# A change to a kernel

A Trainium2 kernel in raw Bass. Each change is traced through the code before it is run; then its result is given, and at the end why.

## The inputs

From the reference program:

~~~python
D_MODEL = 2048
BATCH = 1
SEQ = 256
DEPTH = 2
GRID_W = 64
CTX_LEN = 256
HD = 64
H_A = 8
D_A = H_A * HD
H_B = 12
HKV_B = 4
D_B = H_B * HD
KV_B = HKV_B * HD
H_C = 6
NOPE_C = 128
ROPE_DIM = 64
QK_C = NOPE_C + ROPE_DIM
V_C = 128
D_C = H_C * V_C
Q_LORA = 768
KV_LORA = 512
D_MIX = D_A + D_B + D_C
N_IN = 3 * D_A + D_B + 2 * KV_B + Q_LORA + KV_LORA + ROPE_DIM + D_MIX
NA_ROWS = 8
NA_COLS = 16
SW_WINDOW = 128
SW_BLOCK = 128
Q_BLOCK = 128
ROPE_BASE = 10000.0
ADA_SCALE = 0.5
EPS = 1e-6
NEG_INF = -1e30
DEPTH_2 = 1
MEM_LEN = 256
SG_CHUNK = 128
SG_GROUPS = 8
SG_WIDTH = D_MODEL // 2
SG_GROUP_DIM = SG_WIDTH // SG_GROUPS
GLA_HEADS = 4
GLA_DK = D_MODEL // 2
GLA_DV = D_MODEL
GLA_HEAD_K = GLA_DK // GLA_HEADS
GLA_HEAD_V = GLA_DV // GLA_HEADS
GLA_GATE_RANK = 16
GLA_TAU = 16.0
GLA_CHUNK = 64
GLA_LOG_DECAY_MIN = -1.0
XA_HEADS = 4
XA_HEAD_DIM = 128
XA_WIDTH = XA_HEADS * XA_HEAD_DIM
D_FF = 5632
CONV_WIDTH = 3
_drawn_inputs = setup_inputs
def setup_inputs(seed=0):
    out = dict(first_inputs(seed))
    for name, value in second_inputs(seed + 1).items():
        if name != "x":
            out[name + "_2"] = value
    return out
def setup_inputs(seed=0):
    import zlib
    import numpy as np
    out = dict(_drawn_inputs(seed))
    spreads = {}
    factors = {'norm_w': 8.0,
     'b_ada': 8.0,
     'qn_a': 8.0,
     'kn_a': 8.0,
     'rpb_a': 8.0,
     'qn_b': 8.0,
     'kn_b': 8.0,
     'sink_b': 8.0,
     'qa_norm': 8.0,
     'kva_norm': 8.0,
     'w_qb': 2.855,
     'qn_c': 8.0,
     'kn_c': 8.0,
     'sg_ln_b_2': 64.0,
     'ffn_conv_b_2': 31.608,
     'pre_norm_mix_2': 7.51,
     'sg_ln_g_2': 8.0,
     'sg_b_2': 8.0,
     'gla_w_gate2_2': 8.0,
     'gla_b_gate_2': 24.45,
     'gla_norm_g_2': 8.0,
     'post_norm_mix_2': 8.0,
     'pre_norm_xa_2': 8.0,
     'mem_norm_g_2': 8.0,
     'post_norm_xa_2': 8.0,
     'pre_norm_ffn_2': 8.0,
     'post_norm_ffn_2': 8.0}
    for name, (base, spread) in spreads.items():
        noise = np.random.default_rng([zlib.crc32(name.encode()), seed]).standard_normal(out[name].shape)
        drawn = base * np.exp(spread * noise) if base else spread * noise
        out[name] = __import__('jax').numpy.asarray(drawn.astype(out[name].dtype))
    for name, factor in factors.items():
        out[name] = (out[name] * factor).astype(out[name].dtype)
    return out
~~~

## The kernel

This version passes the check below. Parts that the changes do not touch are left out, as marked.

~~~python
from contextlib import ExitStack
import concourse.bass as bass
from concourse import mybir
F32 = mybir.dt.float32
F32R = mybir.dt.float32r
I32 = mybir.dt.int32
ACT = mybir.ActivationFunctionType
ALU = mybir.AluOpType
AX_X = mybir.AxisListType.X
P = 128
D = 2048
KT = D // P
# ... lines 13 to 15 left out
HD = 64
H_A, H_B, HKV_B, H_C = 8, 12, 4, 6
# ... lines 18 to 24 left out
SC64 = HD ** -0.5
# ... lines 26 to 36 left out
C_ID, C_FLIP, C_COS, C_SIN, C_MA, C_MB, C_TRI, C_BLK, C_SGM = (
# ... lines 38 to 56 left out
class Link:
# ... lines 58 to 63 left out
    def flat(self):
        self.n, self.k = self.n + self.k, 0
    def begin(self, i, start, per):
        self.off = i * per - start * per
    def end(self, iters, per):
        assert self.k == per, (self.k, per)
        self.n, self.k, self.off = self.n + iters * per, 0, 0
def run(eng, n, body, peel=0, link=None, per=0):
    def one(i):
        if link:
            link.flat()
        body(i)
        if link:
            link.flat()
    first, peel = (peel, peel) if peel >= 0 else (0, -peel)
    for i in range(min(first, n)):
        one(i)
    left = n - peel
    if left == 1:
        one(peel)
    elif left > 1:
        if link:
            link.flat()
        with eng.Fori(peel, n) as i:
            if link:
                link.begin(i, peel, per)
            body(i)
        if link:
            link.end(left, per)
def build(nc, A, out, xs):
    ds = bass.ds
    ctx = ExitStack()
    with ctx:
# ... lines 97 to 107 left out
        CN = place("consts", C_N)
        VT = place("vec_t", 116)
        BAT = place("b_ada_t", 96)
        HG = place("head_gain", 16)
        SCT = place("silu_c_t", 32).rearrange("p (s k) -> p k s", s=2)
        SC4 = place("silu_c_split", 64, F32R).rearrange("p (k x) -> p k x", k=KT)
        ADA = place("ada_t", LAYERS * 96).rearrange("p (l f s) -> p l f s", l=LAYERS, s=2)
        AMUL = place("norm_mul", 32).rearrange("p (s k) -> p s k", s=2)
# ... lines 116 to 122 left out
        RI = place("head_rinv", 4 * 35).rearrange("p (t n) -> p t n", t=4)
        SQC = place("c_sums", 8).rearrange("p (t n) -> p t n", t=4)
        RC = place("c_rinv", 8).rearrange("p (t n) -> p t n", t=4)
        NM = place("neg_max", 2)
        SUM = place("exp_sum", 2)
# ... lines 128 to 137 left out
        F = place("f_arena", 24832)
# ... lines 139 to 159 left out
        STQ = F[:, E0 + 6144:E0 + 6656].rearrange("p (t n) -> p t n", t=4)
        STK = F[:, E0 + 6656:E0 + 7168].rearrange("p (t n) -> p t n", t=4)
        QTA, KTA = F[:, E0 + 7168:E0 + 7680], F[:, E0 + 7680:E0 + 8192]
        STB = F[:, E0:E0 + 2048].rearrange("p (j t n) -> p j t n", j=4, t=4)
# ... lines 164 to 177 left out
        ident = CN[:, C_ID:C_ID + P]
        ones = F[:, E0 + 1024:E0 + 1024 + P]
        PS = ctx.enter_context(nc.psum_tensor("ps", [P, 8, NB], F32))
# ... lines 181 to 212 left out
        for l in range(LAYERS):
# ... lines 214 to 220 left out
            phase(f"c{l}", H_C, blk("P", A["w_qb"][l], 3, 2, 0, QK_C) + blk("P", A["w_kvb"][l], 2, 2, 0, 2 * NOPE))
# ... lines 222 to 259 left out
        SQ1 = [32 + sum(W1T[:b]) for b in range(9)]
        acc("win0", [4] * 8)
        acc("kpe0", [1])
        acc("c0", [4] * H_C)
# ... lines 264 to 267 left out
        acc("c1", [4] * H_C)
# ... lines 269 to 276 left out
        def acc_at(name, b, per=1, sub=0):
            if isinstance(b, int):
                return AC[name][b * per + sub]
            f1, d1, p1 = AC[name][per + sub]
            f2, d2, p2 = AC[name][2 * per + sub] if 2 * per + sub < len(AC[name]) else (None,) * 3
# ... lines 282 to 284 left out
        def need_free(st, ti):
            f, _, (pf, pt) = st
            if isinstance(pf, int) and pf + pt == 0:
# ... lines 288 to 316 left out
        UN, un = {}, [0]
        def units(name, n):
            UN[name] = un[0]
            un[0] += n
        for l in range(LAYERS):
# ... lines 322 to 324 left out
            units(f"c{l}", H_C * T)
# ... lines 326 to 333 left out
        stage_ready, qk_tr, qk_ready = sem("stage_ready"), sem("qk_tr"), sem("qk_ready")
        s_done, max_ready, exp_done = sem("s_done"), sem("max_ready"), sem("exp_done")
        t_done, pt_ready, o_done, o_evac = sem("t_done"), sem("pt_ready"), sem("o_done"), sem("o_evac")
# ... lines 337 to 389 left out
        CVT = F[:, 7168:7520].rearrange("p (w f) -> p w f", w=4)
# ... lines 391 to 395 left out
        def _(sp):
            for name in order:
                ph = PH[name]
                def body(i, ph=ph):
                    for j, (kind, kts, cols, src) in enumerate(ph.src):
# ... lines 401 to 411 left out
                        elif isinstance(i, int) and i == 0:
# ... lines 413 to 424 left out
                run(sp, ph.iters, body, peel=1)
# ... lines 426 to 503 left out
        def act_hi(act, ph, i, j):
# ... lines 505 to 507 left out
            if not (isinstance(s, int) and s < SPLIT_SLOTS):
# ... lines 509 to 550 left out
        def pe_ada(pe, ph, i, j, ci, n):
            pe.wait_ge(lo_ready, ph.s(i, j) + 1)
            if ci == 0 and not (isinstance(n, int) and n == 0):
# ... lines 554 to 569 left out
        def dve_ada_bias(dve, l, b, n):
            dve.wait_ge(ada_tr, n + 1)
            bias = BAT[:, ds(48 * l + 4 * b, 4)].unsqueeze(2).broadcast_to([P, 4, 2])
            nc.vector.tensor_tensor(ADA[:, l, ds(4 * b, 4), :], ADAP, bias, ALU.add).then_inc(ada_free, 1)
# ... lines 574 to 582 left out
        def pe_units(pe, nb, US, S, V, vdim, PB, PT):
            n = len(US)
            for k in range(n + 2):
# ... lines 586 to 589 left out
                if 1 <= k <= n:
                    u = k - 1
                    pe.wait_ge(exp_done, nb + u + 1)
                    if u:
                        pe.wait_ge(pt_ready, nb + u)
                    for q in range(len(US[u][1])):
                        tr = nc.tensor.transpose(PS[:, 6, q * P:q * P + P], PB[:, u % 2, q * P:q * P + P], ident)
                    tr.then_inc(t_done, 1)
                if k >= 2:
                    u = k - 2
                    pe.wait_ge(pt_ready, nb + u + 1)
                    if u:
                        pe.wait_ge(o_evac, nb + u)
                    kts = US[u][1]
                    for q, kt in enumerate(kts):
                        mm = nc.tensor.matmul(PS[:, 7, 0:vdim], PT[:, u % 2, q * P:q * P + P], V(u, kt),
                                              start=(q == 0), stop=(q == len(kts) - 1))
                    mm.then_inc(o_done, 1)
        def act_units(act, nb, US, PB, PT, sink=None):
            n = len(US)
            for k in range(n + 1):
                if k < n:
                    w = len(US[k][1]) * P
                    act.wait_ge(max_ready, nb + k + 1)
                    ins = nc.scalar.activation(PB[:, k % 2, 0:w], PS[:, 4 + k % 2, 0:w], ACT.Exp,
                                               bias=NM[:, k % 2:k % 2 + 1], accum_out=SUM[:, k % 2:k % 2 + 1])
                    if sink is not None:
                        ins = nc.scalar.activation(ES[:, k % 2:k % 2 + 1], sink(k), ACT.Exp, bias=NM[:, k % 2:k % 2 + 1])
                    ins.then_inc(exp_done, 1)
                if k >= 1:
                    u = k - 1
# ... lines 621 to 629 stand in the diff
                    b = bias(k) if bias else None
                    if b is not None:
                        sl, ap = b
                        L(nc.vector.tensor_tensor(PS[:, 4 + k % 2, sl], PS[:, 4 + k % 2, sl], ap, ALU.add))
                    mx = nc.vector.tensor_reduce(NM[:, k % 2:k % 2 + 1], PS[:, 4 + k % 2, 0:w], AX_X, ALU.max, negate=True)
                    if nsink is not None:
                        L(mx)
                        mx = nc.vector.tensor_tensor(NM[:, k % 2:k % 2 + 1], NM[:, k % 2:k % 2 + 1], nsink(k), ALU.min)
                    mx.then_inc(max_ready, 1)
                if 1 <= k <= n:
                    u = k - 1
                    q = u % 2
                    dve.wait_ge(exp_done, nb + u + 1)
                    if nsink is not None:
                        L(nc.vector.tensor_tensor(SUM[:, q:q + 1], SUM[:, q:q + 1], ES[:, q:q + 1], ALU.add))
                    L(nc.vector.reciprocal(RS[:, u % 4:u % 4 + 1], SUM[:, q:q + 1]))
                if k >= 2:
                    u = k - 2
                    dve.wait_ge(o_done, nb + u + 1)
                    nc.vector.tensor_scalar(dest(u), PS[:, 7, 0:vdim], RS[:, u % 4:u % 4 + 1], None,
                                            ALU.mult).then_inc(o_evac, 1)
        def attn_links(US, bias, sink):
            return sum((2 if sink else 0) + 1 + (1 if bias and bias(k) is not None else 0) for k in range(len(US)))
# ... lines 653 to 665 left out
        def _(pe):
# ... lines 667 to 672 left out
            def tr_tiles(src, T):
                return [lambda b, t=t: nc.tensor.transpose(PS[:, b, t * P:t * P + P], src(t), ident) for t in range(T)]
# ... lines 675 to 677 left out
            def vrow(v, k, o):
                return lambda b: nc.tensor.transpose(PS[:, b, o:o + k], VR[0:k, v, :], ident[0:k, 0:k])
# ... lines 680 to 682 left out
            for name, n, before in (("ada0", 2, 0), ("ada0b", 6, 2)):
                def ada_body(i):
                    for j in range(8):
                        pe_ada(pe, PH[name], i, j, j, before + i)
                        if j == 1 and not (isinstance(i, int) and i == 0):
                            pe_ada_turn(pe, before + i - 1)
                run(pe, n, ada_body, peel=1)
                pe_ada_turn(pe, before + n - 1)
            ada_n = [8]
            for l in range(LAYERS):
# ... lines 693 to 706 left out
                if l == 0:
                    def win_body(i):
                        st = acc_at("win0", i)
                        for c in range(8):
                            pe_block_part(pe, ph, i, S8, c, 2, NB, x1, range(4), st)
                            if c == 1 and not (isinstance(i, int) and i == 0):
                                pe_ada_turn(pe, ada_n[0] + i - 1)
                        for c in range(8):
                            pe_ada(pe, ph, i, 8 + c, c, ada_n[0] + i)
                    run(pe, 8, win_body, peel=1)
                    ada_n[0] += 8
                    pe_ada_turn(pe, ada_n[0] - 1)
                else:
                    for b in range(8):
                        pe_block(pe, ph, b, S8, 2, NB, x1, range(W1T[b]), AC["win1"][b])
                pe_narrow(pe, PH[f"kpe{l}"], ROPE, XT1, AC[f"kpe{l}"][0])
                if l == 0:
                    pe.wait_ge(ada_free, ada_n[0])
                f, _, _ = AC[f"kpe{l}"][0]
                pe.wait_ge(acc_free, f + 1)
                group(TRN[f"kpe{l}"][0], [lambda b, t=t: nc.tensor.transpose(
                    PS[:, b, t * ROPE:t * ROPE + ROPE], KPT[:, t * P:t * P + P], ident[0:ROPE, 0:ROPE]) for t in range(4)])
                pe.wait_ge(tr_free, TRN[f"kpe{l}"][0] + 1)
                US = a_units(T)
                def a_body(i):
                    pe.wait_ge(stage_ready, 6 * l + i + 1)
                    for t in range(T):
                        tr = nc.tensor.transpose(PS[:, 6, t * P:t * P + P], STQ[:, t, :], ident)
                    tr.then_inc(qk_tr, 1)
                    for t in range(4):
                        tr = nc.tensor.transpose(PS[:, 7, t * P:t * P + P], STK[:, t, :], ident)
                    tr.then_inc(qk_tr, 1)
                    pe.wait_ge(qk_ready, 40 * l + 2 * i + 2)
                    def S(k):
                        hh, t = US[k][0]
                        r = slice(64 * hh, 64 * hh + 64)
                        kr = krange(t)
                        yield nc.tensor.matmul(PS[:, 4 + k % 2, 0:kr.stop - kr.start], QTA[r, t * P:t * P + P],
                                               KTA[r, kr], start=True, stop=True)
                    pe_units(pe, UN[f"a{l}"] + i * len(US), US, S,
                             lambda u, kt: U[:, kt, ds(VA + i * 128 + 64 * US[u][0][0], 64)], HD, PBUF, PTB)
                run(pe, 4, a_body)
                UB = b_units(T)
                def b_body(i):
                    pe.wait_ge(stage_ready, 6 * l + 4 + i + 1)
                    for j in range(4):
                        for t in range(T if j < 3 else 4):
                            tr = nc.tensor.transpose(PS[:, 4 + j, t * P:t * P + P], STB[:, j, t, :], ident)
                        tr.then_inc(qk_tr, 1)
                    pe.wait_ge(qk_ready, 40 * l + 8 + 4 * i + 4)
                    def S(k):
                        j, hh, t = UB[k][0]
                        r = slice(64 * hh, 64 * hh + 64)
                        kr = krange(t)
                        yield nc.tensor.matmul(PS[:, 4 + k % 2, 0:kr.stop - kr.start], QKB[r, j, t * P:t * P + P],
                                               QKB[r, 3, kr], start=True, stop=True)
                    pe_units(pe, UN[f"b{l}"] + i * len(UB), UB, S,
                             lambda u, kt: U[:, kt, ds(VB + i * 128 + 64 * UB[u][0][1], 64)], HD, PBUF, PTB)
                run(pe, 2, b_body)
                pe.wait_ge(o_evac, UN[f"b{l}"] + 2 * len(UB))
                pe.wait_ge(lat_ready, l + 1)
                for k in range(10):
                    col = CQ + k * P
                    group(TRN[f"cq{l}"][0] + k, tr_tiles(lambda t: U[:, t, col:col + P], T if k < 6 else 4))
# ... lines 771 to 777 stand in the diff
                        kts, cols = ph.src[j][1], ph.src[j][2]
                        X, o, kn = (CQT, 0, 6) if j < 2 else (CKVT, QK_C, 4)
                        mm = None
                        for t in range(4):
                            if j == 0:
                                pe.wait_ge(acc_free, need_free(st, t))
                            if j < 2 and t >= T:
                                continue
                            for kk in range(kts):
                                k = (j % 2) * kts + kk
                                mm = nc.tensor.matmul(PS[:, t, o:o + cols], X[:, k, t * P:t * P + P],
                                                      RAW[:, ph.raw_slot(j), kk * cols:(kk + 1) * cols],
                                                      start=(k == 0), stop=(k == kn - 1))
# ... lines 791 to 796 stand in the diff
                        for t in range(T if j < 2 else 4):
                            src = (CS[:, t, lo:lo + n] if j < 2 else CS[:, t, QK_C:QK_C + NOPE] if j == 2
                                   else KRC[:, t, :])
                            tr = nc.tensor.transpose(PS[0:n, 4 + j, t * P:t * P + P], src, ident)
                        tr.then_inc(qk_tr, 1)
                    pe.wait_ge(qk_ready, 40 * l + 16 + 4 * i + 4)
                    def S(k):
                        t = UC[k][0][0]
                        kr = krange(t)
                        o = PS[:, 4 + k % 2, 0:kr.stop - kr.start]
                        yield nc.tensor.matmul(o, QKC[:, 0, t * P:t * P + P], QKC[:, 2, kr], start=True, stop=False)
                        yield nc.tensor.matmul(o, QKC[0:ROPE, 1, t * P:t * P + P], QKC[0:ROPE, 3, kr],
# ... lines 809 to 815 stand in the diff
                    if l == 0:
                        for c in range(8):
                            pe_block_part(pe, ph, b, S8, c, 2, NB, x1, range(T), AC["z0"][b])
                            if c == 1 and b:
                                pe_ada_turn(pe, ada_n[0] + b - 1)
                        for c in range(8):
                            pe_ada(pe, ph, b, 8 + c, c, ada_n[0] + b)
                    else:
                        pe_block(pe, ph, b, S8, 2, NB, x1, range(T), AC["z1"][b])
                if l == 0:
                    ada_n[0] += 4
                    pe_ada_turn(pe, ada_n[0] - 1)
                    pe.wait_ge(ada_free, ada_n[0])
                pe.wait_ge(z_used, 16 * l + 4 * T)
                for k in range(KT):
                    group(TRN[f"y{l}"][0] + k, tr_tiles(lambda t: U[:, t, ocol(k):ocol(k) + P], T))
                ng = 8 if l == 0 else 4
                for k in range(ng):
# ... lines 834 to 839 left out
                if l == 0:
                    def wout_body(i):
                        st = acc_at("wout0", i)
                        for c in range(8):
                            pe_block_part(pe, ph, i, S8, c, 2, NB, x1, range(4), st)
                            if c == 1 and not (isinstance(i, int) and i == 0):
# ... lines 846 to 848 left out
                    run(pe, 4, wout_body, peel=1)
                    ada_n[0] += 4
                    pe_ada_turn(pe, ada_n[0] - 1)
                else:
                    run(pe, 4, lambda i: pe_block(pe, PH["wout1"], i, S8, 2, NB, x1, range(2), acc_at("wout1", i)))
# ... lines 854 to 857 left out
            run(pe, 4, lambda i: pe_block(pe, PH["uv"], i, S8, 2, NB, hT, range(2), acc_at("uv", i)))
            pe.wait_ge(sg_in, 64)
            pe.wait_ge(tr_free, TRN["sgw"][0])
            for k in range(2):
                group(TRN["sgw"][0] + k, [lambda b, g=g: nc.tensor.transpose(
                    PS[:, b, (g % 4) * P:(g % 4) * P + P], SGWR[:, g, :], ident) for g in range(4 * k, 4 * k + 4)])
# ... lines 864 to 876 left out
            run(pe, 4, ma_body)
            pe_narrow(pe, PH["glr"], GR, [HT[:, 0], HT[:, 1]], AC["glr"][0])
            def qkvo_body(i):
                pe_block(pe, PH["qkvo"], i, S8, 2, NB, hT, range(2), acc_at("qkvo", i))
                if isinstance(i, int) and i == 0:
# ... lines 882 to 887 left out
            run(pe, 12, qkvo_body, peel=1)
            pe.wait_ge(tr_free, TRN["gl"][0] + 4)
            pe.wait_ge(gl_a, 1)
            def gla_body(i):
# ... lines 892 to 898 left out
                for t in range(2):
                    for d in range(2):
                        tr = nc.tensor.transpose(PS[:, 6, (2 * t + d) * P:(2 * t + d + 1) * P],
                                                 BCS[:, t, GK + d * P:GK + d * P + P], ident)
                tr.then_inc(gl_dec, 1)
                pe.wait_ge(gl_qk, 3 * i + 2)
                for X, b in ((QIN, 7), (KIN, 0)):
                    for d in range(2):
                        for t in range(2):
                            tr = nc.tensor.transpose(PS[:, b, (2 * d + t) * P:(2 * d + t + 1) * P],
                                                     X[:, t, d * P:d * P + P], ident)
                    tr.then_inc(gl_tr, 1)
# ... lines 911 to 940 left out
            run(pe, GH, gla_body)
# ... lines 942 to 948 left out
            run(pe, 4, mb_body)
# ... lines 950 to 956 left out
            run(pe, 4, lambda i: pe_block(pe, PH["wo2"], i, S8, 2, NB, hT, range(2), acc_at("wo2", i)))
# ... lines 958 to 966 left out
            for h in range(XH):
                group(TRN["qkx"][0] + h, [lambda b, q=q, h=h: nc.tensor.transpose(
                    PS[:, b, q * P:q * P + P], (QX if q < 2 else KX)[:, q % 2, h * XD:h * XD + XD], ident)
# ... lines 970 to 975 left out
            pe_units(pe, UN["x"], XU, SX, lambda u, kt: VX[:, kt, XU[u][0][0] * XD:XU[u][0][0] * XD + XD], XD, PBX, PTX)
            pe.wait_ge(o_evac, UN["x"] + len(XU))
# ... lines 978 to 983 left out
            run(pe, 2, xo_body)
# ... lines 985 to 989 left out
            group(TRN["conv"][0], [lambda b, w=w: nc.tensor.transpose(
                PS[:, b, 2 * FT * w:2 * FT * w + 2 * FT], VRC[0:2 * FT, w, :], ident[0:2 * FT, 0:2 * FT])
# ... lines 992 to 995 left out
            def up_body(i):
                for b in range(2):
                    for c in range(8):
                        j = 8 * b + c
                        pe.wait_ge(lo_ready, ph.s(i, j) + 1)
                        for f in (2 * (c // 4), 2 * (c // 4) + 1):
                            if c % 4 == 0 and not (isinstance(i, int) and i == 0):
# ... lines 1003 to 1013 left out
            run(pe, 11, up_body, peel=1)
# ... lines 1015 to 1020 left out
            run(pe, 2, dn_body)
        @block.scalar
        def _(act):
# ... lines 1024 to 1027 left out
            def to_split(name, n, tmp, w, scale=None, bias=None):
                n0, s0 = TRN[name]
                for k in range(n):
# ... lines 1031 to 1035 left out
                    if scale is None:
                        nc.scalar.copy(dst, src).then_inc(tr_free, 1)
                    else:
                        nc.scalar.activation(dst, src, ACT.Copy, scale=scale(k)).then_inc(tr_free, 1)
# ... lines 1040 to 1045 left out
            def sums(name, src, T, junk, scale_dst=None):
# ... lines 1047 to 1050 left out
                if scale_dst is not None:
                    act.wait_ge(rinv_ready, m + 1)
                    for t in range(T):
                        ins = nc.scalar.activation(scale_dst[:, t], src[:, t], ACT.Copy, scale=RINV[:, t:t + 1])
# ... lines 1055 to 1058 left out
            def hi_loop(ph, js, evac, peel=1, last=True):
                def body(i):
                    for q, j in enumerate(js):
# ... lines 1062 to 1065 left out
                        elif q == 0 and evac and not (isinstance(i, int) and i == 0):
                            evac(i - 1)
                run(act, ph.iters, body, peel=peel)
                if evac and last and len(js) <= 8:
                    evac(ph.iters - 1)
            def evac_to(name, ph, j, T, dst, fn=ACT.Copy):
# ... lines 1072 to 1081 left out
            nc.scalar.mul(HG[:, 0:2], PS[:, 4, 384:386], SC64)
            nc.scalar.copy(HG[:, 2:4], PS[:, 4, 386:388])
            nc.scalar.mul(HG[:, 4:6], PS[:, 4, 388:390], SC192)
            nc.scalar.copy(HG[:, 6:16], PS[:, 4, 390:400])
# ... lines 1086 to 1088 left out
            for l in range(LAYERS):
# ... lines 1090 to 1100 left out
                for t in range(2):
                    ins = nc.scalar.activation(X4[:, t], X4[:, t], ACT.Copy, scale=RINV[:, t:t + 1])
# ... lines 1103 to 1107 left out
                for k in range(KT):
# ... lines 1109 to 1112 left out
                    for st in range(2):
                        ins = nc.scalar.activation(TMP[:, s % 2, 256 * st:256 * st + 256],
                                                   PS[:, 4 + (n0 + k) % 4, 256 * st:256 * st + 256], ACT.Identity,
                                                   scale=AMUL[:, st, k:k + 1], bias=ADA[:, l, k, st:st + 1])
# ... lines 1117 to 1125 left out
                if l == 0:
                    def win_body(i):
                        for q in S16:
                            act_hi(act, ph, i, q)
                            if q > 8 and q % 2:
                                t = (q - 9) // 2
                                u_evac(i, t, 4, None if isinstance(i, int) and i == 0 else 4 * i + t - 3)
                    run(act, 8, win_body, peel=1)
# ... lines 1134 to 1143 left out
                act.wait_ge(ada_free, 16)
                gemm_wait(act, AC[f"kpe{l}"][0], 0, 1, ph, 0, 0)
                nc.scalar.copy(KPT, PS[0:ROPE, 0, :]).then_inc(acc_free, 1)
                def kpe(b):
                    v = b[:, 0:4 * ROPE].rearrange("p (t n) -> p t n", t=4)
                    nc.scalar.activation(SQK, v, ACT.Square).then_inc(ss_ready, 1)
                    return nc.scalar.copy(U[:, :, KPE:KPE + ROPE], v)
                copies(TRN[f"kpe{l}"][0], kpe)
                root(f"u{l}", RI[:, :, 0:34], RI[:, :, 0:34])
                act.wait_ge(rinv_ready, NI[f"u{l}"] + 1)
                for t in range(4):
                    if t < T:
                        nc.scalar.activation(U[:, t, CQ:CQ + Q_LORA], U[:, t, CQ:CQ + Q_LORA], ACT.Copy,
                                             scale=RI[:, t, 32:33])
                    ins = nc.scalar.activation(U[:, t, CKV:CKV + KV_LORA], U[:, t, CKV:CKV + KV_LORA], ACT.Copy,
                                               scale=RI[:, t, 33:34])
                ins.then_inc(lat_ready, 1)
                US = a_units(T)
                def a_body(i):
                    b = 40 * l + 2 * i
                    act.wait_ge(qk_tr, b + 1)
                    nc.scalar.activation(QTA[:, 0:T * P], PS[:, 6, 0:T * P], ACT.Copy, scale=HG[:, l:l + 1]).then_inc(qk_ready, 1)
                    act.wait_ge(qk_tr, b + 2)
                    nc.scalar.activation(KTA, PS[:, 7, :], ACT.Copy, scale=HG[:, 2 + l:3 + l]).then_inc(qk_ready, 1)
                    act_units(act, UN[f"a{l}"] + i * len(US), US, PBUF, PTB)
                run(act, 4, a_body)
                UB = b_units(T)
                def b_body(i):
                    for j in range(4):
                        act.wait_ge(qk_tr, 40 * l + 8 + 4 * i + j + 1)
                        w = P * (T if j < 3 else 4)
                        nc.scalar.copy(QKB[:, j, 0:w], PS[:, 4 + j, 0:w]).then_inc(qk_ready, 1)
                    def sink(k):
                        j, hh, _ = UB[k][0]
                        return GB[:, l, ds(256 + 6 * i + 3 * hh + j, 1)]
                    act_units(act, UN[f"b{l}"] + i * len(UB), UB, PBUF, PTB, sink)
                run(act, 2, b_body)
                for k in range(10):
                    w = P * (T if k < 6 else 4)
                    dst = CQT[:, k, 0:w] if k < 6 else CKVT[:, k - 6, 0:w]
                    v = 96 + 6 * l + k if k < 6 else 108 + 4 * l + k - 6
                    copies(TRN[f"cq{l}"][0] + k, lambda b: nc.scalar.activation(
                        dst, b[:, 0:w], ACT.Copy, scale=VT[:, v:v + 1]))
                ph = PH[f"c{l}"]
                UC = c_units(T)
                def c_body(i):
                    st = acc_at(f"c{l}", i)
                    for t in range(4):
                        if t < 3:
                            act.wait_ge(acc_done, st[1] + t + 1)
                        else:
                            act.wait_ge(plain_used, ph.p(i, 3) + 1)
                        o = 0 if t < T else QK_C
                        nc.scalar.copy(CS[:, t, o:448], PS[:, t, o:448]).then_inc(acc_free, 1)
                    act.wait_ge(acc_free, st[0] + 4)
                    squares([(JUNKC, CS[:, t, 0:QK_C], SQC[:, t, 0:1]) for t in range(T)]
                            + [(JUNKC[:, 0:NOPE], CS[:, t, QK_C:QK_C + NOPE], SQC[:, t, 1:2]) for t in range(4)], c_raw)
                    act.wait_ge(c_ms, 6 * l + i + 1)
                    nc.scalar.activation(RC, SQC, ACT.Sqrt).then_inc(c_rt, 1)
                    for j in range(4):
                        act.wait_ge(qk_tr, 40 * l + 16 + 4 * i + j + 1)
                        w, n = P * (T if j < 2 else 4), (NOPE if j % 2 == 0 else ROPE)
                        if j % 2 == 0:
                            ins = nc.scalar.activation(QKC[:, j, 0:w], PS[:, 4 + j, 0:w], ACT.Copy,
                                                       scale=HG[:, 4 + j + l:5 + j + l])
                        else:
                            ins = nc.scalar.copy(QKC[0:n, j, 0:w], PS[0:n, 4 + j, 0:w])
                        ins.then_inc(qk_ready, 1)
                    act_units(act, UN[f"c{l}"] + i * len(UC), UC, PBC, PTC)
                run(act, H_C, c_body, link=L, per=T + 3)
# ... lines 1214 to 1243 left out
            def sig_loop(name, js):
# ... lines 1245 to 1254 left out
                run(act, 4, body, peel=0)
# ... lines 1256 to 1269 left out
            def log_exp():
                L(nc.scalar.activation(LA, LA, ACT.Exp, scale=-1.0))
            def log_ln():
                nc.scalar.activation(LA, LA, ACT.Ln, bias=1.0).then_inc(gl_l, 1)
# ... lines 1274 to 1290 left out
            def gla_body(i):
# ... lines 1292 to 1298 left out
                nc.scalar.activation(E2, BCS[:, :, 0:GK], ACT.Exp, scale=-1.0).then_inc(gl_exp, 1)
# ... lines 1300 to 1313 left out
            run(act, GH, gla_body)
# ... lines 1315 to 1336 left out
            for j in range(8):
# ... lines 1338 to 1345 left out
                if j == 6:
                    act.wait_ge(rinv_ready, NI["hx"] + 1)
                    for t in range(2):
                        ins = nc.scalar.activation(MRG[:, t], X2[:, t], ACT.Copy, scale=RINV[:, t:t + 1])
# ... lines 1350 to 1360 left out
            act_units(act, UN["x"], XU, PBX, PTX)
# ... lines 1362 to 1383 left out
            def aff(i, b, f):
# ... lines 1385 to 1390 left out
                nc.scalar.activation(CV[:, b, f, :], PS[:, 4 * b + f, 0:256], ACT.Identity, scale=CVT[:, 2, ds(c, 1)],
                                     bias=CVT[:, 3, ds(c, 1)]).then_inc(up_aff, 1)
# ... lines 1393 to 1401 left out
            def up_body(i):
                for b in range(2):
                    for c in range(8):
                        act_hi(act, ph, i, 8 * b + c)
                        pi, pb = (i, 0) if b else (i - 1, 1)
                        if isinstance(pi, int) and pi < 0:
# ... lines 1408 to 1410 left out
            run(act, 11, up_body, peel=1)
# ... lines 1412 to 1430 left out
        def _(dve):
# ... lines 1432 to 1454 left out
            def lo_loop(ph, js, evac=None, links=0, later=None, own=None):
                def body(i):
                    for q, j in enumerate(js):
# ... lines 1458 to 1460 left out
                        for fn, at in ((evac, 0), (later, 3)):
                            if fn and q == at and not (isinstance(i, int) and i == 0):
                                fn(i - 1)
                run(dve, ph.iters, body, peel=1, link=L, per=links)
# ... lines 1465 to 1495 left out
            for l in range(LAYERS):
# ... lines 1497 to 1533 left out
                def u_sums(i, t, n):
                    dve.wait_ge(sq_ready, n + 1)
                    V.tensor_reduce(SSA[:, t, ds(8 * i, 8)], SQ4[:, t, :].rearrange("p (h n) -> p h n", n=HD),
                                    AX_X, ALU.add).then_inc(sq_used, 1)
                if l == 0:
                    ph = PH["win0"]
                    def win_body(i):
                        for q in S16:
                            dve_lo(dve, ph, i, q)
                            if not (isinstance(i, int) and i == 0):
# ... lines 1544 to 1550 left out
                    run(dve, 8, win_body, peel=1)
# ... lines 1552 to 1565 left out
                V.tensor_reduce(SSL[:, :, 0:1], SSA[:, :, CQ // HD:CKV // HD], AX_X, ALU.add)
                L(V.tensor_reduce(SSL[:, :, 1:2], SSA[:, :, CKV // HD:KPE // HD], AX_X, ALU.add))
                V.tensor_scalar(RI[:, :, 0:16], SSA[:, :, 0:16], 1.0 / HD, EPS, ALU.mult, ALU.add)
                V.tensor_scalar(RI[:, :, 16:32], SSA[:, :, QB // HD:VB // HD], 1.0 / HD, EPS, ALU.mult, ALU.add)
# ... lines 1570 to 1572 left out
                V.tensor_reduce(SSL[:, :, 2:3], SQK, AX_X, ALU.add).then_inc(ms_ready, 1)
                dve.wait_ge(rt_ready, m + 1)
                V.reciprocal(RI[:, :, 0:34], RI[:, :, 0:34]).then_inc(rinv_ready, 1)
                dve.wait_ge(rinv_ready, m + 1)
                for t in range(4):
                    q = U[:, t, QB:QB + 12 * HD].rearrange("p (h n) -> p h n", n=HD)
                    k = U[:, t, KB:KB + 4 * HD].rearrange("p (h n) -> p h n", n=HD)
                    for x, n, tab in ((q, 12, 0), (k, 4, 1)):
                        if t < 2:
                            L(rope(x, RT[:, tab, 0, t], RT[:, tab, 1, t],
                                   SQT[:, 0, 0:n * HD].rearrange("p (h n) -> p h n", n=HD),
                                   SQT[:, 1, 0:n * HD].rearrange("p (h n) -> p h n", n=HD), n))
                        elif t < T or tab == 1:
                            L(TT(x, x, bc(g[tab], n), ALU.mult))
                kl = U[:, 0:2, KPE:KPE + ROPE]
                L(rope2(kl, RT[:, 3], SQT[:, 0, 0:128].rearrange("p (t n) -> p t n", t=2),
                        SQT[:, 0, 128:256].rearrange("p (t n) -> p t n", t=2)))
                kc = U[:, 2:4, KPE:KPE + ROPE]
# ... lines 1591 to 1603 stand in the diff
                            "p h k -> p (h k)"))
# ... lines 1605 to 1612 stand in the diff
                        for hh in range(2):
                            h = 6 * i + 3 * hh + j
                            TT(STB[:, j, 0:T, hh * HD:hh * HD + HD], U[:, 0:T, ds(QB + h * HD, HD)],
                               RI[:, 0:T, ds(16 + h, 1)].broadcast_to([P, T, HD]), ALU.mult)
                    TT(STB[:, 3, :, :].rearrange("p t (h n) -> p t h n", n=HD),
                       U[:, :, ds(KB + i * 128, 128)].rearrange("p t (h n) -> p t h n", n=HD),
                       RI[:, :, ds(28 + 2 * i, 2)].unsqueeze(3).broadcast_to([P, 4, 2, HD]),
                       ALU.mult).then_inc(stage_ready, 1)
                    def bias(k):
                        j, hh, t = UB[k][0]
                        return None if t >= 2 else (slice(128, 256) if t == 0 else slice(0, 128),
                                                    CN[:, C_MB + t * P:C_MB + t * P + P])
                    def dest(u):
                        j, hh, t = UB[u][0]
                        return U[:, t, ds(QB + (6 * i + 3 * hh + j) * HD, HD)]
                    def nsink(k):
                        j, hh, t = UB[k][0]
                        return NSINK[:, ds(6 * i + 3 * hh + j, 1)]
                    dve_units(dve, L, UN[f"b{l}"] + i * len(UB), UB, bias, dest, HD, nsink)
                run(dve, 2, b_body, link=L, per=3 * len(UB) + sum(1 for u in UB if u[0][2] < 2))
                UC = c_units(T)
                def c_body(i):
                    b = 6 * l + i
                    dve.wait_ge(c_raw, b + 1)
                    L(TT(SQC[:, :, 1:2], SQC[:, :, 1:2], SSL[:, :, 2:3], ALU.add))
                    V.tensor_scalar(SQC, SQC, 1.0 / QK_C, EPS, ALU.mult, ALU.add).then_inc(c_ms, 1)
                    dve.wait_ge(c_rt, b + 1)
                    L(V.reciprocal(RC, RC))
                    q = CS[:, 0:T, 0:QK_C]
                    TT(q, q, RC[:, 0:T, 0:1].broadcast_to([P, T, QK_C]), ALU.mult)
                    k = CS[:, :, QK_C:QK_C + NOPE]
                    TT(k, k, RC[:, :, 1:2].broadcast_to([P, 4, NOPE]), ALU.mult)
                    L(TT(KRC, U[:, :, KPE:KPE + ROPE], RC[:, :, 1:2].broadcast_to([P, 4, ROPE]), ALU.mult))
                    if T > 2:
                        qc = CS[:, 2:4, NOPE:QK_C]
                        TT(qc, qc, bc(g[2], 2), ALU.mult)
                    rope2(CS[:, 0:2, NOPE:QK_C], RT[:, 2], RTC[:, 0], RTC[:, 1]).then_inc(c_stage, 1)
                    dve_units(dve, L, UN[f"c{l}"] + i * len(UC), UC, None,
                              lambda u: U[:, UC[u][0][0], ds(CQ + i * NOPE, NOPE)], NOPE)
                run(dve, H_C, c_body, link=L, per=4 + len(UC))
                dve.wait_ge(o_evac, UN[f"c{l}"] + H_C * len(UC))
# ... lines 1654 to 1691 left out
                for k in range(8 if l == 0 else 4):
# ... lines 1693 to 1696 left out
                    TT(DIAG[:, k % 2, :].rearrange("p (f n) -> p f n", f=4), bc(ident, 4), gate,
# ... lines 1698 to 1743 left out
            for k in range(4):
                n, t, gh = TRN["sg"][0] + k, k // 2, k % 2
                dve.wait_ge(tr_done, n + 1)
                for gq in range(4):
                    gg = 4 * gh + gq
                    u = ZU[:, t, gg * P:gg * P + P]
                    ins = V.scalar_tensor_tensor(u, PS[:, 4 + n % 4, gq * P:gq * P + P], HG[:, 8 + gg:9 + gg], u,
# ... lines 1751 to 1781 left out
            run(dve, 12, lambda i: [dve_lo(dve, PH["qkvo"], i, j) for j in range(8)], peel=-3)
# ... lines 1783 to 1808 left out
            run(dve, GH, gla_body)
# ... lines 1810 to 1863 left out
            dve_units(dve, L, UN["x"], XU, None, lambda u: OX[:, XU[u][0][1], XU[u][0][0] * XD:XU[u][0][0] * XD + XD], XD)
            split("ox", 4, TMP2, 256, lambda x, k: YT[:, x, k, :])
            run(dve, 2, lambda i: [dve_lo(dve, PH["xo"], i, j) for j in range(4)])
# ... lines 1867 to 1890 left out
            def up_body(i):
                for b in range(2):
                    for c in range(8):
                        dve_lo(dve, ph, i, 8 * b + c)
                        pi, pb = (i, 0) if b else (i - 1, 1)
                        if isinstance(pi, int) and pi < 0:
# ... lines 1897 to 1899 left out
            run(dve, 11, up_body, peel=1, link=L, per=8)
# ... lines 1901 to 1903 left out
            run(dve, 2, lambda i: [dve_lo(dve, PH["down"], i, j) for j in range(44)])
# ... lines 1905 to 1954 left out
~~~

## The check

Each version is built for the chip and then run in the instruction-level simulator with its race detector on. The run must end, and the outputs must be finite and agree with the reference within bounds. A version can fail by a data race, a semaphore race, a deadlock, NaN or inf, wrong values, a read of memory that it has not written, or a refusal by the build. The simulator fills memory that was never written with NaN and refuses most reads of bytes that still belong to an earlier tile. The race detector takes semaphore waits and drains, with what follows from them, as order. Queue order serves between TensorE's matmuls and transposes, except in the row-tile case below; on another engine it does not order a compute instruction's write after an earlier compute instruction's read, whatever the distance. It also counts as data races, when nothing orders them, two engines on one PSUM bank and 32-partition quadrant, reads included; two matmuls from different row tiles of one tiling mode into one bank and quadrant; and two Pool instructions in which different Q7 cores both read or both write the same 16 partitions, the cores being counted from each operand's start partition. A wait on an engine's compute instruction covers its earlier compute instructions. Most reads of SBUF or PSUM bytes last written under another tensor's name are refused, padding included.

## Change 1, to the kernel above

~~~diff
--- before.py
+++ after.py
@@ -621,9 +621,11 @@
                     w = len(US[u][1]) * P
                     act.wait_ge(t_done, nb + u + 1)
                     nc.scalar.copy(PT[:, u % 2, 0:w], PS[:, 6, 0:w]).then_inc(pt_ready, 1)
-        def dve_units(dve, L, nb, US, bias, dest, vdim, nsink=None):
+        def dve_units(dve, L, nb, US, bias, dest, vdim, nsink=None, ahead=None):
             n = len(US)
             for k in range(n + 2):
+                if k == 3 and ahead:
+                    ahead()
                 if k < n:
                     w = len(US[k][1]) * P
                     dve.wait_ge(s_done, nb + k + 1)
@@ -771,7 +773,7 @@
                 pe.wait_ge(tr_free, TRN[f"cq{l}"][0] + 10)
                 ph = PH[f"c{l}"]
                 UC = c_units(T)
-                def c_body(i):
+                def c_gemm(i):
                     st = acc_at(f"c{l}", i)
                     for j in range(4):
                         pe.wait_ge(raw_full[ph.raw_slot(j)], ph.raw_full(i, j))
@@ -791,6 +793,9 @@
                             if j == 3 and t < 3:
                                 mm.then_inc(acc_done, 1)
                         mm.then_inc(plain_used, 1)
+                def c_body(i):
+                    if not (isinstance(i, int) and i == H_C - 1):
+                        c_gemm(i + 1)
                     pe.wait_ge(c_stage, 6 * l + i + 1)
                     for j in range(4):
                         n, lo = (NOPE, 0) if j % 2 == 0 else (ROPE, NOPE)
@@ -809,7 +814,9 @@
                                                start=False, stop=True)
                     pe_units(pe, UN[f"c{l}"] + i * len(UC), UC, S,
                              lambda u, kt: CS[:, kt, QK_C + NOPE:QK_C + 2 * NOPE], NOPE, PBC, PTC)
-                run(pe, H_C, c_body)
+                c_gemm(0)
+                run(pe, H_C - 1, c_body)
+                c_body(H_C - 1)
                 pe.wait_ge(o_evac, UN[f"c{l}"] + H_C * len(UC))
                 ph = PH[f"z{l}"]
                 for b in range(4):
@@ -1591,13 +1598,14 @@
                 L(TT(kc, kc, bc(g[3], 2), ALU.mult))
                 US = a_units(T)
                 bias_a = [None]
-                def a_body(i):
+                def a_stage(i):
                     for o, n, dst in ((QA, T, STQ), (KA, 4, STK)):
                         h0 = (o // HD) + 2 * i
                         ins = TT(dst[:, 0:n].rearrange("p t (h n) -> p t h n", n=HD),
                                  U[:, 0:n, ds(o + i * 128, 128)].rearrange("p t (h n) -> p t h n", n=HD),
                                  RI[:, 0:n, ds(h0, 2)].unsqueeze(3).broadcast_to([P, n, 2, HD]), ALU.mult)
                     ins.then_inc(stage_ready, 1)
+                def a_body(i):
                     def bias(k):
                         hh, t = US[k][0]
                         return None if t >= 2 else (slice(0, 256), BIASA[:, t, ds(2 * i + hh, 1), :].rearrange(
@@ -1605,8 +1613,13 @@
                     def dest(u):
                         hh, t = US[u][0]
                         return U[:, t, ds(QA + i * 128 + 64 * hh, HD)]
-                    dve_units(dve, L, UN[f"a{l}"] + i * len(US), US, bias, dest, HD)
-                run(dve, 4, a_body, link=L, per=len(US) + sum(1 for u in US if u[0][1] < 2))
+                    dve_units(dve, L, UN[f"a{l}"] + i * len(US), US, bias, dest, HD, None,
+                              None if isinstance(i, int) and i == 3 else lambda: a_stage(i + 1))
+                a_stage(0)
+                run(dve, 3, a_body, link=L, per=len(US) + sum(1 for u in US if u[0][1] < 2))
+                L.flat()
+                a_body(3)
+                L.flat()
                 UB = b_units(T)
                 def b_body(i):
                     for j in range(3):
~~~

### Trace

Step 1. The hunks, in order.
- `dve_units` gains `ahead=None`, called once at `k == 3`, before that trip's score work.
- PE `c_body` is split. `c_gemm(i)` holds the projection into PS banks 0-3, with `acc_free`, `acc_done`, `plain_used` and the RAW slots. `c_body(i)` first issues `c_gemm(i + 1)` unless i is the int `H_C - 1`, then waits `c_stage`.
- The PE driver becomes `c_gemm(0)`, `run(pe, H_C - 1, c_body)`, `c_body(H_C - 1)`.
- DVE `a_body` is split. `a_stage(i)` writes STQ and STK and increments `stage_ready`; `a_body(i)` keeps the units.
- The DVE driver becomes `a_stage(0)`, a loop of 3 whose `ahead` is `a_stage(i + 1)`, then `a_body(3)` between `L.flat()` calls.

Step 2. Does `ahead` always fire, with the right index? The loop is `range(n + 2)`, so k reaches 3 whenever n is at least 2. The a units run over two heads `hh` and tiles t, so n is at least 2. Trips i = 0, 1, 2 stage 1, 2, 3, and `a_body(3)` passes `None`. Stages 0 to 3 give 4 increments of `stage_ready`, and PE waits `6 * l + i + 1` for i = 0..3, then `6 * l + 4 + i + 1` in the b phase. The counts agree.

Step 3. Does the Link count hold? `a_stage` makes no `L(...)` call, so `per=len(US) + ...` still counts reciprocals plus bias adds. `Link.end` asserts `self.k == per` for the Fori of 3 trips, and `a_body(3)` is folded in by `flat`. The assertion is met.

Step 4. Can `a_stage(i + 1)` overwrite STQ or STK while PE still transposes pair i from them? PE issues those transposes, waits `qk_ready`, then issues S(0), S(1), S(2). DVE at k = 2 has already waited `s_done, nb + 3`, which comes from a later PE instruction and so covers the transposes. Its U reads are columns `QA + (i+1)*128`, while `dest` of pair i writes `QA + i*128 + 64*hh`; these are disjoint. The WAR on the staging buffers is closed by `dve.wait_ge(s_done, nb + k + 1)`.

Step 5. `stage_ready` for pair i+1 now arrives early, so what did the old position order besides STQ? PE's `a_body(i + 1)` starts with
`pe.wait_ge(stage_ready, 6 * l + i + 1)` (with its own i), then transposes into `PS[:, 6, ...]` and `PS[:, 7, ...]`, with no wait between them.
Bank 6: its last reader in pair i is ACT's copy into PT, incrementing `pt_ready`. PE's last trip, k = n + 1 with u = n - 1, waits `pt_ready, nb + n`. That reader is finished.
Bank 7: the last writer is PE's `matmul(PS[:, 7, 0:vdim], ...)` for u = n - 1, and its reader is DVE's `tensor_scalar(dest(u), PS[:, 7, 0:vdim], ...)` incrementing `o_evac`. PE waits `o_evac, nb + u` = nb + n - 1 before that matmul, so the evacuation numbered nb + n is never awaited inside `pe_units`.

Step 6. Numbers for layer 0, pair 0, with base nb and n = 8 if T is 4. In its last trip PE waits `pt_ready` nb+8 and `o_evac` nb+7, issues the final o matmul and increments `o_done` to nb+8. It then enters the body for i = 1 and waits `stage_ready` 2. Previously DVE raised that to 2 only after the whole of pair 0, including the evacuation of u = 7, so the wait covered it. Now DVE raises it at k = 3, after evacuating u = 0 only. PE passes at once, writes 4 transposes of STQ into bank 6, then 4 of STK into bank 7 columns 0..511. DVE meanwhile waits `o_done` nb+8 and reads bank 7 columns 0..63 to evacuate u = 7. Nothing orders that read against the transposes. The Trainium skill's PSUM page says that TensorE writing and VectorE reading one bank and quadrant at once collide and must be guarded by semaphore. The same holds for pairs 1→2 and 2→3. Left-out lines 586 to 589 sit inside `pe_units`, in program order after the new pair's transposes or before the printed tail of each trip. In the final trip of pair 0 they cannot supply `o_evac` nb+8, since they precede the matmul that this evacuation needs.

Step 7. Into the b phase: DVE's `b_body` staging follows `a_body(3)` in full, so PE's `stage_ready` wait there still covers the last a evacuation. That edge is intact.

Step 8. The c split: are indices and PSUM legal? `run(pe, 5, c_body)` has a runtime i in 0..4 and `c_gemm(i + 1)` covers 1..5; `c_gemm(0)` and `c_body(5)` complete 6 and 6. Banks 0-3 for head i+1 wait `acc_free, need_free(st, t)`, released by ACT's CS copies for head i, which wait on head i's own gemm. The transposes and units use banks 4-7. No cycle appears in the printed waits.

Step 9. CS, though, has one copy. ACT's `c_body(i + 1)` writes `CS[:, t, o:448]` after `acc_done, st[1] + t + 1`, or `plain_used` for t = 3. PE's V operand for head i is `CS[:, kt, QK_C + NOPE:QK_C + 2 * NOPE]`, columns 320..447. Formerly the gemm for head i+1 followed every o matmul of head i on PE, so `acc_done` covered them. Now that gemm precedes them and `acc_done` is already high. ACT's last wait in head i is `t_done, nb + n`, raised by the transposes of u = n - 1; the o matmul of u = n - 2 is issued after it in the same trip, and u = n - 1 follows after `pt_ready` nb + n. ACT raises that `pt_ready` with its own copy and goes straight on to overwrite CS. `acc_free` and `c_raw` concern banks and sums, not V. This is a second unordered write against a read, in SBUF.

Step 10. Weighing. The a-phase bank 7 race is met first, in layer 0 between pairs 0 and 1; the CS race follows in the c phase. Both are missing orders on every schedule, not matters of luck, and the race detector looks at order. Value damage to the last unit would be a consequence, and no build refusal or hang was found. The forecast is a data race, first between PE's STK transposes into PSUM bank 7 and DVE's last evacuation from it.

Verdict before the run: it fails with a data race (chance of passing: 3 in 100).

### Result

The version failed with a data race.

~~~text
PsumBankConflict: PSUM bank conflict (core 0): DVE READ(ps) and the earlier PE WRITE(ps) both use PSUM bank 7, partitions 0-31, and nothing orders them: the earlier instruction is PE instruction #2312 and engine DVE is only synchronized with PE instructions through #2304.
Prior Instruction I-3145 :  PE Matmult out=[dt.float32@ps_set+3968:[[4096, 128], [1, 128]]] in=[dt.float32@consts_52_set:[[1218, 128], [1, 128]], dt.float32@f_arena_79_set+23680:[[24832, 128], [1, 128]]] start_tensor_calc=True stop_tensor_calc=True is_transpose=True tile_size=(128, 128) tile_position=(0, 0)  update:S[qk_tr]++1
Current Instruction I-16872 : DVE TensorScalarPtr out=[dt.float32@f_arena_79_set:R[DVE_tmp_16870][[24832, 128], [1, 64]]] in=[dt.float32@ps_set+3584:[[4096, 128], [1, 64]], dt.float32@exp_rsum_72_set+3:[[4, 128], [1, 1]]] op0=AluOpType.mult reverse0=False op1=AluOpType.bypass reverse1=False apply_transpose=False is_tensor_scalar_addr=False is_scalar_tensor_tensor=False is_tensor_tensor_scan=False negate_second_output=False  update:S[o_evac]++1
~~~

## Trying a fix

Steps 5 and 6 found it: PE #2312, the STK transpose raising `qk_tr`, writes bank 7 before DVE's evacuation raising `o_evac`; DVE knows PE through #2304. PE must await the pair's last `o_evac`. Step 9's CS overwrite needs ACT to await `o_done`.

~~~diff
--- before.py
+++ after.py
@@ -748,4 +748,5 @@
                     pe_units(pe, UN[f"a{l}"] + i * len(US), US, S,
                              lambda u, kt: U[:, kt, ds(VA + i * 128 + 64 * US[u][0][0], 64)], HD, PBUF, PTB)
+                    pe.wait_ge(o_evac, UN[f"a{l}"] + i * len(US) + len(US))
                 run(pe, 4, a_body)
                 UB = b_units(T)
@@ -1195,4 +1196,5 @@
                 UC = c_units(T)
                 def c_body(i):
+                    act.wait_ge(o_done, UN[f"c{l}"] + i * len(UC))
                     st = acc_at(f"c{l}", i)
                     for t in range(4):
~~~

The `o_evac` wait closes each pair before the next transposes, and DVE can reach that count from `o_done` alone. ACT's `o_done` wait keeps CS until head i-1's last V read; PE issues that read before `c_gemm(i + 1)`, so no cycle arises. Early staging and the early projection remain. The risk left is a left-out count in `acc_at` or `need_free`, or an arena alias, that the first fault hid. Chance of passing: 84 in 100.

The patched version passed the check.

The run confirms that the two waits together suffice for the check; no run tested the ACT hunk alone, and the patched version was not run on a chip. The patch cures the fault and keeps the early staging and projection. It gives up the overlap of the STQ transposes into bank 6 with the last evacuation: the `o_evac` wait could stand between the two transpose groups, before the STK one.

## Why change 1 failed

A PSUM bank and quadrant that another engine has read may be written again only after a wait, or what follows from waits and drains, that covers that engine's last read. In the passing kernel `ins.then_inc(stage_ready, 1)` for the next pair followed the whole `dve_units` of the pair before, so PE's `stage_ready` wait also covered the last evacuation of bank 7, which `pe_units` leaves unawaited.

The same rule holds for CS: the gemm of head i+1 used to follow the o matmuls of head i, so `acc_done` covered their V reads. No run showed this second fault by itself.

A chip is exposed too: the skill's PSUM page says a TensorE write and VectorE read on one bank and quadrant raise an error and can return wrong data, and the STK transposes also overwrite columns 0 to 63.

The trace in hindsight. The forecast was right. Step 5 decided it, by asking what the old place of `stage_ready` had ordered; step 6 followed it to the pair of accesses that the message names. Steps 5, 6 and 9 hold. Step 4 lists the reads of U too narrowly: `a_stage` also reads the K columns from `KA + (i+1)*128` for STK. The printed `dest` of the a phase writes only columns counted from `QA`, so this does not bear on the fault. Step 2's unit layout, and so step 6's n = 8, rested on the left-out `a_units`, and step 6 said "if T is 4". The second fault, step 9's overwrite of CS before the o matmuls read it, was not reached by the failing run. The patched version orders it by `act.wait_ge(o_done, UN[f"c{l}"] + i * len(UC))` before the CS copies.

To carry over. When work and its semaphore increment are moved earlier on an engine, list the work on that engine which the old increment also covered and the new one precedes. Then check each buffer, in PSUM or SBUF, that an engine waiting on the increment touches next, for a conflicting access in that list that no other wait covers.
